# A change to a kernel

A Trainium2 kernel in raw Bass. Each change is traced through the code before it is run; then its result is given, and at the end why.

## The inputs

From the reference program:

~~~python
D_MODEL = 1024
BATCH = 1
SEQ = 1024
DEPTH = 1
GRID_W = 64
CTX_LEN = 256
HY_WIDTH = D_MODEL // 4
NA_HEAD_DIM = 64
NA_WIDTH = D_MODEL // 2
NA_HEADS = NA_WIDTH // NA_HEAD_DIM
LRU_WIDTH = D_MODEL // 4
LRU_BLOCKS = 4
MIX_WIDTH = HY_WIDTH + NA_WIDTH + LRU_WIDTH
IN_WIDTH = 3 * HY_WIDTH + 3 * NA_WIDTH + 2 * LRU_WIDTH
HY_ORDER = 2
HY_SHORT_CONV = 3
HY_BANDS = 16
HY_EMB = 2 * HY_BANDS + 1
HY_FILTER_HIDDEN = 64
HY_FAST_DECAY = 0.3
HY_SLOW_DECAY = 1.5
HY_DECAY_TARGET = 1e-2
NA_WIN_ROWS = 8
NA_WIN_COLS = 16
NA_COL_BLOCK = 16
NA_KEY_COLS = 32
LRU_CONV = 4
LRU_C = 8.0
D_FF = -(-8 * D_MODEL // (3 * 256)) * 256
RMS_EPS = 1e-6
NEG_INF = -1e30
kernel_name = 'hybrid_hyena_natten_rglru_diffusion_block'
~~~

The reference program's inputs, by name, type and shape:

~~~text
x: float32 [1, 1024, 1024]
c: float32 [1, 1024]
ctx: float32 [1, 256, 1024]
c_ctx: float32 [1024]
ada_w: float32 [1, 1024, 6144]
ada_b: float32 [1, 6144]
g_mix_pre: float32 [1, 1024]
g_mix_post: float32 [1, 1024]
g_ffn_pre: float32 [1, 1024]
g_ffn_post: float32 [1, 1024]
w_in: float32 [1, 1024, 2816]
w_out: float32 [1, 1024, 1024]
hy_conv_w: float32 [1, 3, 768]
hy_conv_b: float32 [1, 768]
hy_f_w1: float32 [1, 33, 64]
hy_f_b1: float32 [1, 64]
hy_f_w2: float32 [1, 64, 64]
hy_f_b2: float32 [1, 64]
hy_f_w3: float32 [1, 64, 1024]
hy_f_freq: float32 [1, 2, 64]
hy_bias: float32 [1, 2, 256]
na_rpb: float32 [1, 8, 15, 31]
lru_conv_w: float32 [1, 4, 256]
lru_conv_b: float32 [1, 256]
lru_wa: float32 [1, 2, 4, 64, 64]
lru_ba: float32 [1, 2, 256]
lru_wi: float32 [1, 2, 4, 64, 64]
lru_bi: float32 [1, 2, 256]
lru_lam: float32 [1, 2, 256]
ffn_w_gu: float32 [1, 1024, 5632]
ffn_w_down: float32 [1, 2816, 1024]
~~~

## The kernel

This version passes the check below. Parts that the changes do not touch are left out, as marked.

~~~python
import math
from contextlib import ExitStack
import numpy as np
import concourse.bass as bass
from concourse import mybir
F32 = mybir.dt.float32
F32R = mybir.dt.float32r
ALU = mybir.AluOpType
ACT = mybir.ActivationFunctionType
AX = mybir.AxisListType.X
ds = bass.ds
P = 128
D = 1024
SEQ = 1024
CTX = 256
KT = D // P
HALF = 512
GRID_W = 64
ROWS = SEQ // GRID_W
HY = D // 4
HEADS = 8
DH = 64
WIN_R, WIN_C = 8, 16
FF = 2816
FT = FF // P
ALL = CTX + SEQ
# ... lines 27 to 29 left out
TWO_PI_HEAD = 6.28125
TWO_PI_REST = 2.0 * math.pi - TWO_PI_HEAD
# ... lines 32 to 44 stand in the diff
M_LAST = (2, 3, 0, 1, 4, 5, 6, 7)
FEATS = (18, 19, 20, 21) + tuple(range(6)) + tuple(range(10, 18)) + tuple(range(6, 10))
# ... lines 47 to 50 left out
    for fi in range(2, len(FEATS)):
# ... lines 52 to 54 left out
FIRST = [min(j for j, job in enumerate(JOBS) if job[0] == fi) for fi in range(len(FEATS))]
LAST = [max(j for j, job in enumerate(JOBS) if job[0] == fi) for fi in range(len(FEATS))]
# ... lines 57 to 61 left out
ACT_ONLY = 20
RSQ2 = math.sqrt(0.5)
# ... lines 64 to 76 stand in the diff
    a = np.arange(P)
    th = np.stack([np.pi * (((8 * a[:, None] + b) * (2 * a[None, :] + 1)) % 4096) / 2048 for b in range(RAD)])
    ftab = np.stack([np.cos(th), -np.sin(th)], 2)
# ... lines 80 to 82 left out
    tt = t.astype(np.float32) / np.float32(SEQ)
    bands = np.arange(1, 17, dtype=np.float32)
    ang = np.float32(2 * math.pi) * tt[:, None] * bands[None, :]
    z = np.concatenate([tt[:, None], np.cos(ang), np.sin(ang)], 1).astype(np.float32).T
    deltas = np.abs(np.linspace(math.log(1e-2) / 0.3, math.log(1e-2) / 1.5, HY, dtype=np.float32))
    decay = np.exp(-tt[:, None] * deltas[None, :]).astype(np.float32)
    mask = []
    for rb, kind, _ in TABLES:
        kc0, w = KIND_COLS[kind]
        cb = (0, 1, 3)[kind]
        r, c = np.divmod(np.arange(P), 16)
        r, c = rb * 8 + r, cb * 16 + c
        r0, c0 = np.clip(r - WIN_R // 2, 0, ROWS - WIN_R), np.clip(c - WIN_C // 2, 0, GRID_W - WIN_C)
        kr, kc = 4 * rb + np.arange(KROWS), kc0 + np.arange(w)
        ok_r = (kr[None] >= r0[:, None]) & (kr[None] < r0[:, None] + WIN_R)
        ok_c = (kc[None] >= c0[:, None]) & (kc[None] < c0[:, None] + WIN_C)
        ok = (ok_r[:, :, None] & ok_c[:, None, :]).reshape(P, 3, 4, w).transpose(0, 1, 3, 2)
# ... lines 100 to 110 stand in the diff
KROWS = 12
KIND_COLS = ((0, 24), (8, 32), (40, 24))
# ... lines 113 to 130 left out
def program(nc, A, out):
    ctx = ExitStack()
    with ctx:
# ... lines 134 to 138 left out
        P_HY, P_Q, P_KV, P_XG, H_, S_, SM = 24576, 49152, 65536, 116736, 124928, 157696, 206848
        arena = nc.alloc_sbuf_tensor("arena", [P, 212832 // 4], F32)
        raw = at("raw", 0, [2, D])
        w_hi = at("w_hi", 8192, [2, D], F32R)
        w_lo = at("w_lo", 16384, [2, D], F32R)
# ... lines 144 to 149 left out
        ha_hi = at("ha_hi", H_, [KT, ALL], F32R)
        ha_lo = at("ha_lo", H_ + 40960, [KT, ALL], F32R)
        xm = at("xm", H_ + 40960, [KT, ALL])
        eo = at("eo", P_HY, [RAD, 2, 2 * HY])
        eo_lo = at("eo_lo", P_HY, [RAD, 2, 2 * HY], F32R)
        eo_hi = at("eo_hi", 57344, [RAD, 2, 2 * HY], F32R)
        kev = at("kev", 106496, [2, 2, 2 * HY])
        ktmp = at("ktmp", 122880, [2 * HY])
# ... lines 158 to 162 left out
        hb_row = [at("hb_row0", H_ + 8192, [2 * HY], F32R), at("hb_row1", H_ + 3072, [2 * HY], F32R)]
        one_row = at("one_row", H_ + 18432, [P], F32R)
# ... lines 165 to 170 left out
        h2f = at("h2f", H_ + 10240, [HALF])
        w3s = at("w3s", H_ + 12288, [2, 2, HY])
        w3eo = at("w3eo", H_ + 16384, [2, 2, HY])
# ... lines 174 to 298 left out
        ps = ctx.enter_context(nc.psum_tensor("ps", [P, 8, 512], F32))
# ... lines 300 to 306 left out
        ks_out = [sem(f"ks_out{r}") for r in range(2)]
        spec = nc.dram_tensor("spec", (2, RAD, P, 2, HY), F32, kind="Internal").ap()
        lraw_ld = [sem("lraw_ld0"), sem("lraw_ld1")]
        lfree = [sem("lfree0"), sem("lfree1")]
        lhi, llo, ljob, x_r, k_bias, e_lod, v_ed = [sem(n) for n in ("lhi", "llo", "ljob", "x_r", "k_bias", "e_lod", "v_ed")]
        kraw_ld = [sem("kraw_ld0"), sem("kraw_ld1")]
        khi, klo, kjob, kv_rd, kv_ok, k_acc, e_hi, e_lo, x_lod = [
            sem(n) for n in ("khi", "klo", "kjob", "kv_rd", "kv_ok", "k_acc", "e_hi", "e_lo", "x_lod")]
# ... lines 315 to 324 left out
        k_ps, k_abs, k_eo, k_fix, kc_ok = [sem(n) for n in ("k_ps", "k_abs", "k_eo", "k_fix", "kc_ok")]
        amix_ok = sem("amix_ok")
        x_sq, x_rs, x_sqrt, x_n, x_tp, x_mod, x_hi, x_lo = [sem("x_" + n) for n in ("sq", "rs", "sqrt", "n", "tp", "mod", "hi", "lo")]
# ... lines 328 to 341 left out
        n_rc, N_RC0 = f1_ps, 8
        n_rb, N_RB0 = f1_cp, 8
        raw2_ld, RAW2_LD0 = kspec_ld, 128
        pc_ld, PC_LD0 = g_ld, 256
        a_out, A_OUT0 = lraw_ld, 176
        a0_ld, A0_LD0 = kraw_ld, 64
        a1_ld, A1_LD0 = x_ld[2:], 16
        p1_out, P1_OUT0 = ks_out, 256
# ... lines 350 to 356 stand in the diff
        tl_ok, TL_OK0 = x_mod, 24
# ... lines 358 to 373 stand in the diff
        p1_d = nc.dram_tensor("p1_d", (FT, P, HALF), F32, kind="Internal").ap()
        cg_d = nc.dram_tensor("cg_d", (FT, P, HALF), F32, kind="Internal").ap()
# ... lines 376 to 380 left out
        w_in = A["w_in"][0].rearrange("(k p) n -> p k n", p=P)
        w_out = A["w_out"][0].rearrange("(k p) n -> p k n", p=P)
        w_gu = A["ffn_w_gu"][0].rearrange("(k p) n -> p k n", p=P)
# ... lines 384 to 392 left out
        def first_rows(o):
            first, second = (0, 8) if o else (24, 32)
# ... lines 395 to 404 left out
        def lat_pieces(j):
# ... lines 406 to 419 left out
            row, end = max(a - CTX, 0) // GRID_W, (z - CTX) // GRID_W
# ... lines 421 to 430 left out
        def value_tiles(g):
            bank = ps[:, 4 + g % 4, :]
# ... lines 433 to 449 left out
        def _(sp):
            sp.dma_start(rowsC[0:1, :].rearrange("p (a n) -> p a n", a=2), A["hy_f_b1"].unsqueeze(1).broadcast_to([1, 2, 64])).then_inc(id_ld, 16)
            sp.dma_start(rowsC[1:2, :].rearrange("p (a n) -> p a n", a=2), A["hy_f_b2"].unsqueeze(1).broadcast_to([1, 2, 64])).then_inc(id_ld, 16)
            sp.dma_start(rowsC[2:4, :].rearrange("p (a n) -> p a n", a=2), A["hy_f_freq"][0].unsqueeze(1).broadcast_to([2, 2, 64])).then_inc(id_ld, 16)
            sp.dma_start(ident[:], A["ident"]).then_inc(id_ld, 16)
# ... lines 455 to 466 left out
            sp.dma_start(selc[:], A["selc"]).then_inc(par_ld, 16)
            sp.dma_start(ones[:], A["ones"]).then_inc(par_ld, 16)
            def raw_dma(b, J, src, nk=KT, first=False):
                if not first:
                    sp.wait_ge(lo_done, J - 1)
                sp.dma_start(raw[:, b, 0:nk * P].rearrange("p (k n) -> p k n", n=P), src).then_inc(raw_ld[b], 16)
# ... lines 473 to 485 left out
            def lat_raw(fi):
                if fi >= 2:
                    sp.wait_ge(llo, fi - 1)
                f = FEATS[fi]
                sp.dma_start(raw[:, fi % 2, :].rearrange("p (k n) -> p k n", n=P), w_in[:, :, f * P:(f + 1) * P]).then_inc(lraw_ld[fi % 2], 16)
            sp.dma_start(hrow[0:1, :], A["hy_bias"].rearrange("a o c -> a (o c)")).then_inc(par_ld, 16)
# ... lines 492 to 498 stand in the diff
            k_raw(1)
            for q in range(4):
                sp.dma_start(ada0[q][:], ada[:, :, q * HALF:(q + 1) * HALF]).then_inc(mix_ld[q], 16)
            def x_dma(n):
# ... lines 503 to 514 stand in the diff
                x_dma(n)
            sp.wait_ge(k_eo, 2 * RAD)
            x_dma(9)
            sp.wait_ge(ada_mm, 2)
# ... lines 519 to 545 stand in the diff
                for d in range(2):
                    for c in range(2):
                        for e in range(2):
                            sp.dma_start(l_w[64 * e:64 * e + 64, g * 4 + d * 2 + c, :], A[name][0, d, 2 * c + e]).then_inc(lw_ld, 16)
            for fi in range(2, 4):
                lat_raw(fi)
            sp.wait_ge(rz_ld, 16)
            sp.dma_start(rpad[:, 4:19, 8:39], A["na_rpb"][0]).then_inc(rp_ld, 16)
# ... lines 554 to 563 left out
            def fft_filter(o):
                for j in range(RAD):
                    dst = kf1[:, j] if o else kf0[0][:, j] if j < 6 else kf0[1][:, j - 6]
                    sp.dma_start(dst, spec[o, j]).then_inc(kspec_ld[o], 16)
# ... lines 568 to 594 left out
            sp.dma_start(mask[:], A["mask"]).then_inc(mask_ld, 16)
# ... lines 596 to 725 left out
        def _(act):
            def split(J, half, b):
                act.wait_ge(raw_ld[b], half * 16 + 16)
                if not isinstance(J, int) or J >= 2:
                    act.wait_ge(job_done, J - 1)
                act.activation(w_hi[:, b, :], raw[:, b, :], ACT.Copy).then_inc(hi_done, 1)
# ... lines 732 to 744 left out
            act.dma_start(zf[0:33, :], A["zfeat"]).then_inc(flt_ld, 16)
            act.dma_start(w12[0:33, 0, :], A["hy_f_w1"][0]).then_inc(flt_ld, 16)
            for j in range(2):
                act.dma_start(w12[64 * j:64 * j + 64, 1, :], A["hy_f_w2"][0]).then_inc(id_ld, 16)
            for j in range(2):
                act.dma_start(w3s[64 * j:64 * j + 64].rearrange("p o x c -> p (o x c)"), A["hy_f_w3"][0]).then_inc(dec_ld, 16)
            act.dma_start(dec[:], A["decay"]).then_inc(dec_ld, 16)
            stats_dma(6)
            stats_dma(7)
            for layer, dst in ((0, h1), (1, h2f)):
# ... lines 755 to 761 left out
            act.wait_ge(lam_d, 1)
            act.activation(lam[:, 1, :], lam[:, 0, :], ACT.Exp, scale=-1.0).then_inc(lam_a, 1)
# ... lines 764 to 770 stand in the diff
            mean_square(7)
            def filter_head(k):
                act.activation(eo_hi[:, k].rearrange("p x c -> p (x c)"), eo[:, k].rearrange("p x c -> p (x c)"), ACT.Copy).then_inc(e_hi, 1)
            def magnitudes(t):
# ... lines 775 to 780 left out
                act.activation(kabs[t % 2][:], eo[:, TILE[t]], ACT.Abs).then_inc(k_abs, 1)
# ... lines 782 to 790 left out
            def mod_rows(ch):
# ... lines 792 to 796 left out
                act.activation(arow[:, ch % 2, :], ps[:, 6 - 2 * (ch % 2), :], ACT.Copy).then_inc(arow_ok, 1)
            def head_of(J):
                split(J, J // 2, J % 2)
            def normalise(n):
                if n >= 8:
                    act.wait_ge(late_ld[n - 8], 16)
                else:
                    act.wait_ge(x_ld[n % 6], 16 * (n // 6 + 1))
                act.activation(xin_all(n), xin_all(n), ACT.Copy, scale=rx[:, n:n + 1]).then_inc(x_n, 1)
            def input_heads(G, half):
                a, z = TURNS[G]
                for k in range(4 * half, 4 * half + 4):
# ... lines 809 to 818 stand in the diff
            mean_square(8)
            for n in range(4):
                mean_square(n)
            act.wait_ge(k_bias, 1)
            spectrum_copy(0)
            k_head(2)
# ... lines 825 to 830 left out
            act.activation(rx[:], rx[:], ACT.Sqrt).then_inc(x_sqrt, 1)
# ... lines 832 to 864 stand in the diff
                pieces = lat_pieces(j)
                for i, (dst, src, scale) in enumerate(pieces):
                    ins = act.activation(dst, src, ACT.Copy, scale=scale)
# ... lines 868 to 892 left out
            def channels_in(c):
                act.wait_ge(c_tp, c + 1)
                act.activation(p_hy[:, c, :], ps[:, 4 + 2 * (c % 2):6 + 2 * (c % 2), :].rearrange("p a n -> p (a n)"),
                               ACT.Copy).then_inc(c_ev, 1)
            def second_in(o, i):
# ... lines 898 to 907 stand in the diff
                act.wait_ge(ks_out[r], 256)
            def by_block(ap, rb):
                return ap[:, rb * HALF:(rb + 1) * HALF].rearrange("p (r b c) -> p b r c", b=4, c=16)
            def key_heads(hp):
# ... lines 912 to 914 left out
                act.activation(kh[b][:], p_kv[:, hp, :], ACT.Copy).then_inc(kh_ok, 1)
                for rb in range(2):
                    ins = act.activation(qh[b][:, 4 * rb:4 * rb + 4].rearrange("p b (r c) -> p b r c", c=16), by_block(p_q[:, hp, :], rb), ACT.Copy)
# ... lines 918 to 963 left out
            def mix_head(k):
                if 2 <= k < 6:
                    act.wait_ge(ot_free, 8 * (k - 1))
                act.activation(hm_hi[k][:], mix_src(k, 0), ACT.Copy).then_inc(m_hi, 1)
            for g in VALUES_ACT:
                act.wait_ge(v_tp, g + 1)
                dst, src = value_tiles(g)
                act.activation(dst, src, ACT.Copy).then_inc(v_ev, 1)
# ... lines 972 to 1118 left out
            for n, m in enumerate(M_LAST[1::2]):
# ... lines 1120 to 1123 left out
                act.activation(yd[:, m, :], ps[:, m, :], ACT.Copy).then_inc(y0_a, 1)
            def x1_columns(q):
                act.wait_ge(t_tp, q + 1)
                act.activation(x1t[:, q, :], ps[:, 4 + 2 * (q % 2):6 + 2 * (q % 2), :].rearrange("p a b -> p (a b)"), ACT.Copy).then_inc(t_ev, 1)
            def down_out(k):
# ... lines 1129 to 1134 left out
                act.activation(ydg[:, k % 2, :], ps[:, 2 + k % 2, :], ACT.Copy, scale=gffn[:, k:k + 1]).then_inc(dn_free, 1)
            act.activation(arec[:, 0, :], ones[:, 0:2], ACT.Sqrt)
            act.wait_ge(a1_lo, A1_LO0 + FT)
# ... lines 1138 to 1153 left out
        def _(pool):
            def rest(i, J0, b):
                pool.wait_ge(hi_done, i * 2 + (J0 + b + 1))
                pool.tensor_tensor(w_lo[:, b, :], raw[:, b, :], w_hi[:, b, :].bitcast(F32), ALU.subtract).then_inc(lo_done, 1)
# ... lines 1158 to 1161 left out
            def lat_rest(fi):
# ... lines 1163 to 1166 left out
                    pool.wait_ge(llo, fi)
                pool.wait_ge(lhi, fi + 1)
# ... lines 1169 to 1184 stand in the diff
            k_rest(0)
            for n, k in enumerate(TILE):
                if n not in DVE_SPLIT:
                    pool.wait_ge(k_abs, n + 1)
                    pool.wait_ge(e_hi, n + 1)
                    pool.tensor_tensor(eo_lo[:, k].rearrange("p x c -> p (x c)"), eo[:, k].rearrange("p x c -> p (x c)"),
                                       eo_hi[:, k].bitcast(F32).rearrange("p x c -> p (x c)"), ALU.subtract).then_inc(e_lo, 1)
            k_rest(1)
# ... lines 1193 to 1201 stand in the diff
            lat_rest(1)
            input_rests(2, 1)
            for fi in range(2, len(FEATS)):
                lat_rest(fi)
            def key_rests(hp):
                b = hp % 2
                pool.wait_ge(kh_ok, 2 * hp + 1)
                for a in range(0, ALL, ALL // 4):
                    part = slice(a, a + ALL // 4)
# ... lines 1211 to 1254 left out
            def pair_rest(u, r):
                src = raw2[:, u % 2, 1, HALF:D] if r == 3 else (s3, s2, s1, None, s4)[r][:]
                pool.wait_ge(wh_ok, WH_OK0 + NP * u + r + 1)
                pool.tensor_tensor(wlo[r][:], src, whi[r][:].bitcast(F32), ALU.subtract).then_inc(wl_ok, 1)
# ... lines 1259 to 1272 left out
        def _(dve):
# ... lines 1274 to 1322 left out
            def tap_rest(n):
# ... lines 1324 to 1326 left out
                dve.tensor_tensor(eo_lo[:, k].rearrange("p x c -> p (x c)"), eo[:, k].rearrange("p x c -> p (x c)"),
                                  eo_hi[:, k].bitcast(F32).rearrange("p x c -> p (x c)"), ALU.subtract).then_inc(e_lod, 1)
            def window_taps(p, x):
                dve.wait_ge(k_ps, 2 * p + x + 1)
                for e in range(2):
                    k = TILE[2 * p + e]
                    dve.tensor_tensor(eo[:, k, x].rearrange("p (o c) -> p o c", o=2),
                                      ps[:, 2 * e + x, :].rearrange("p (o c) -> p o c", o=2),
                                      dec[:, k:k + 1, :].broadcast_to([P, 2, HY]), ALU.mult).then_inc(k_eo, 1)
# ... lines 1336 to 1339 left out
            dve.nop().then_inc(lam_d, 1)
# ... lines 1341 to 1345 left out
            dve.nop().then_inc(k_fix, 1)
# ... lines 1347 to 1365 left out
            dve.wait_ge(k_eo, 4 * RAD // 2)
            link(dve.tensor_copy(one_row[0:1, :], ones[0:1, :]))
            dve.wait_ge(k_acc, RAD)
# ... lines 1369 to 1371 left out
            dve.tensor_tensor(hb_row[1][0:1, :], hrow[0:1, :], hb_row[0][0:1, :].bitcast(F32), ALU.subtract).then_inc(k_bias, 1)
            dve.tensor_scalar(nrow[0:1, :], ps[0:1, 5, :], float(SEQ), None, ALU.mult).then_inc(nrow_ok, 1)
# ... lines 1374 to 1393 left out
            def modulate(G, half):
                a, z = TURNS[G]
                cond = 0 if G else 1
                ks = range(4 * half, 4 * half + 4)
                for k in ks:
# ... lines 1399 to 1425 stand in the diff
            link(dve.tensor_scalar(amix[:], mod[:, 8:16, :], 1.0, None, ALU.add))
# ... lines 1427 to 1437 stand in the diff
                dve.wait_ge(ljob, j + 1)
                for dst, src, scale in lat_pieces(j):
                    ins = dve.tensor_scalar(dst, src, scale, None, ALU.mult)
# ... lines 1441 to 1447 stand in the diff
                link(dve.tensor_scalar(u[:], xr, w(2), colB[:, 32 + c:33 + c], ALU.mult, ALU.add))
                for k, sh in ((0, -2), (1, -1), (3, 1)):
# ... lines 1450 to 1453 left out
                dve.nop().then_inc(l_conv, 1)
            def lru_inner(c):
# ... lines 1456 to 1461 left out
                dve.nop().then_inc(l_dve, 1)
# ... lines 1463 to 1468 left out
            def lru_forward(q):
                link(dve.tensor_tensor_scan(l_h[:], l_a[0][:], l_i[0][:], 0.0, ALU.mult, ALU.add))
                dve.nop().then_inc(l_done, 1)
# ... lines 1472 to 1476 left out
            def lru_join(q, acts):
# ... lines 1478 to 1482 left out
                dve.nop().then_inc(l_done, 1)
            def short_conv(c):
# ... lines 1485 to 1492 left out
                dve.nop().then_inc(c_ok, 1)
# ... lines 1494 to 1499 left out
            def first_stage(o, lists):
                for part in range(2):
# ... lines 1502 to 1509 left out
                    dve.nop().then_inc(f1_ev, 1)
                    dve.wait_ge(dchain, link.n)
                    dve.nop().then_inc(f1_ev, 1)
            def later_stages(x, free, sign, signal=None):
# ... lines 1514 to 1528 left out
                y0, y4, A, B, S, R = a1, e0, d1, f0, d3, e1
# ... lines 1530 to 1755 left out
            def input_rests(j):
                for r in range(4):
                    dve.wait_ge(th_ok, TH_OK0 + NP * j + r + 1)
                    dve.tensor_tensor(t_lo[r][:, j, :], tsum[:, j % 2, r, :], t_hi[r][:, j, :].bitcast(F32), ALU.subtract).then_inc(tl_ok, 1)
                dve.wait_ge(th_ok, TH_OK0 + NP * j + 5)
                dve.scalar_tensor_tensor(t_lo[4][:, j, :], u1[:, 4 + j, :], mod[:, 28 + j, 0:1], t_hi[4][:, j, :].bitcast(F32),
                                         ALU.add, ALU.subtract).then_inc(tl_ok, 1)
# ... lines 1763 to 1861 left out
            dve.nop().then_inc(n_sum, 1)
# ... lines 1863 to 1868 left out
            dve.nop().then_inc(n_fin, 1)
            for k in range(1, KT - 1):
                dve.wait_ge(y_sq, k + 1)
                link(dve.tensor_tensor(nrm[:], sqf[:] if k == 1 else nrm[:], sq[:, k % 2, :], ALU.add))
                dve.nop().then_inc(y_add, 1)
# ... lines 1874 to 1883 left out
            dve.nop().then_inc(n_sum, 1)
# ... lines 1885 to 1897 left out
        def _(pe):
# ... lines 1899 to 1919 left out
            for j in range(2):
                jj = slice(64 * j, 64 * j + 64)
                ins = pe.matmul(ps[jj, 5, :], w12[jj, 1, :], h1[jj, :], start=True, stop=True)
# ... lines 1923 to 1926 left out
            def taps(p, x):
# ... lines 1928 to 1983 stand in the diff
                    pe.transpose(ps[:, 5, b:b + 1], nrow[0:1, b * P:(b + 1) * P], ident[0:1, 0:1])
# ... lines 1985 to 1998 left out
            def turn_input(G, half):
                a, z = TURNS[G]
                pe.wait_ge(amix_ok, 1)
                pe.wait_ge(x_n, z)
                for k in range(4 * half, 4 * half + 4):
                    if G or half:
                        pe.wait_ge(x_mod, KT * G + k - 3)
                    for n in range(a, z):
                        ins = pe.transpose(ps[:, 4 + k % 4, (n - a) * P:(n - a + 1) * P], xin_cols(n, k), ident[:])
                    ins.then_inc(x_tp, 1)
            pe.wait_ge(k_e, 1)
            pe.wait_ge(f_sin, 2)
            for p in range(RAD // 2):
# ... lines 2012 to 2014 left out
            for t in range(RAD // 2):
                filter_norm(t)
# ... lines 2017 to 2045 stand in the diff
                        pe.matmul(dst, w_hi[:, b, k * P:(k + 1) * P], x[:, k, a:z], start=k == 0 and n == 0, stop=False)
# ... lines 2047 to 2049 left out
                for k in range(KT):
                    ins = pe.matmul(dst, w_lo[:, b, k * P:(k + 1) * P], ha_hi[:, k, a:z], start=False, stop=k == KT - 1)
# ... lines 2052 to 2064 left out
            def turn_channels(c):
# ... lines 2066 to 2070 left out
                for t in range(RAD):
                    bank = 4 + 2 * (c % 2) + t // 4
# ... lines 2073 to 2089 left out
            def inverse(o, part, v):
                pe.wait_ge(tab_ld, 16 * (4 * o + part + 3))
                pe.wait_ge(c_ev, 6 if o else 4)
                for i in (2 * part, 2 * part + 1):
                    pe.wait_ge(v_ok, 3 * o + min(i, 2) + 1)
                    for e, b in enumerate(PAIRS[i]):
                        for r in range(2):
# ... lines 2097 to 2103 stand in the diff
                        pe.wait_ge(l_gate, 24)
                    for c in TURN_AT[j]:
# ... lines 2106 to 2108 left out
                    forward(*FORWARD_AT[j])
                if j in INVERSE_AT:
# ... lines 2111 to 2116 stand in the diff
                    lru_gates(GATES_AFTER[j])
            def scores(n):
# ... lines 2119 to 2138 left out
            for g in range(18):
# ... lines 2140 to 2143 left out
                if g - 4 in VALUES_ACT:
                    pe.wait_ge(v_ev, VALUES_ACT.index(g - 4) + 1)
                elif g >= 4:
                    pe.wait_ge(v_ed, VALUES_DVE.index(g - 4) + 1)
# ... lines 2148 to 2427 left out
~~~

## The check

Each version is built for the chip and then run in the instruction-level simulator with its race detector on. The run must end, and the outputs must be finite and agree with the reference within bounds. A version can fail by a data race, a semaphore race, a deadlock, NaN or inf, wrong values, a read of memory that it has not written, or a refusal by the build. The simulator fills memory that was never written with NaN and refuses most reads of bytes that still belong to an earlier tile.

## Change 1, to the kernel above

~~~diff
--- before.py
+++ after.py
@@ -32,13 +32,16 @@
 J_OUT, J_PRE = 0, 16
 E_OUT = 0
 RAD = 8
-TAPS = ((0, 0), (1, 2), (1, 0), (1, 3), (1, 1), (0, 3), (0, 1), (0, 2))
-TILE = tuple(4 * par + i for par, i in TAPS)
+TAPS = ((0, 0), (0, 1), (2, 0), (2, 1), (1, 0), (1, 1), (3, 0), (3, 1))
+TILE = tuple(2 * r + j for r, j in TAPS)
+PLACE, BANK = TILE + TILE[4:], (0, 0, 1, 1, 2, 2, 2, 2, 3, 3, 3, 3)
 DVE_SPLIT = (3, 6, 7)
 SQUARES = (6, 7, 8, 0, 1, 2, 3, 9, 4, 5)
-PART = (1, 0, 1, 0, 1, 0, 0, 1)
+PART = (1, 0, 1, 0)
+TABLE, ODD_TABLE, TABLE_DONE = (0, 2, 3, 5), (1, 1, 4, 4), (3, 7, 8, 11, 15, 16)
+FIRST_TILES, SECOND_TILES = ((0, 4), (7, 3)), ((2, 6), (5, 1))
 TURNS = ((0, 2), (2, 6), (6, 10))
-PLUS, MINUS = (0, 7, 1, 6), (4, 3, 5, 2)
+RESTS_POOL = ((0, 1, 2), (0, 1, 2), (0, 2))
 J_DN = J_PRE + FT
 J_D2 = J_DN + FT
 NP = 5
@@ -64,13 +67,15 @@
 def host_tables():
     t = np.arange(SEQ)
     g = np.arange(P)
-    ktab = np.zeros((P, 4, 2, 2, 4, P))
-    for m in range(4):
-        f, sign = (256 * (m // 2) + g, 1.0) if m % 2 == 0 else (256 * (m // 2) + 255 - g, -1.0)
-        for par in range(2):
-            for i in range(4):
-                th = np.pi * (((256 * i + 2 * g + par)[:, None] * (2 * f + 1)[None, :]) % 4096) / 2048
-                ktab[:, m, 0, par, i], ktab[:, m, 1, par, i] = np.cos(th), -sign * np.sin(th)
+    ktab = np.zeros((P, 6, RAD, P))
+    for m in range(2):
+        f, s = (g, -1.0) if m == 0 else (255 - g, 1.0)
+        for i, (r, j) in enumerate(TAPS):
+            th = np.pi * (((512 * j + 4 * g + r)[:, None] * (2 * f + 1)[None, :]) % 4096) / 2048
+            ktab[:, 3 * m, i], ktab[:, 3 * m + 2, i] = s * np.sin(th), np.cos(th)
+            if r % 2:
+                q = 1.0 if r == 1 else -1.0
+                ktab[:, 3 * m + 1, i - 4], ktab[:, 3 * m + 1, i] = s * q * np.cos(th), -q * np.sin(th)
     selc = np.zeros((P, 2))
     for r in range(4):
         selc[32 * r, 0], selc[32 * r + 1, 1] = 1.0, 1.0
@@ -100,11 +105,11 @@
         mask.append(np.where(ok, 0.0, NEG).reshape(P, KROWS * w))
     mask = np.concatenate(mask, 1)
     return {
-        "ktab": np.ascontiguousarray(ktab.reshape(P, 8 * SEQ).astype(np.float32)),
+        "ktab": np.ascontiguousarray(ktab.reshape(P, 6 * SEQ).astype(np.float32)),
         "selc": np.ascontiguousarray(selc.astype(np.float32)),
         "ftab": np.ascontiguousarray(ftab.reshape(P, RAD * 2 * P).astype(np.float32)),
         "itab": np.ascontiguousarray(itab.reshape(P, RAD * 2 * P).astype(np.float32)), "zfeat": np.ascontiguousarray(z),
-        "decay": np.ascontiguousarray(decay.reshape(4, P, 2, HY).transpose(1, 2, 0, 3).reshape(P, KT, HY)),
+        "decay": np.ascontiguousarray(decay.reshape(2, P, 4, HY).transpose(1, 2, 0, 3).reshape(P, KT, HY)),
         "mask": np.ascontiguousarray(mask.astype(np.float32)), "ident": np.eye(P, dtype=np.float32),
         "ones": np.ones((P, P), np.float32),
     }
@@ -350,7 +355,7 @@
         cg_out, CG_OUT0 = ada_ld, 256
         p1_ps, P1_PS0 = ljob, 54
         p1_ev, P1_EV0 = lhi, 22
-        c_eva, C_EVA0 = kv_rd, 8
+        c_eva, C_EVA0 = kv_rd, 12
         u_ok, U_OK0 = kv_ok, 8
         t_sum, T_SUM0 = k_eo, 16
         th_ok, TH_OK0 = x_hi, 24
@@ -358,16 +363,16 @@
         x1_out, X1_OUT0 = par_ld, 272
         x1_ld, X1_LD0 = flt_ld, 32
         s_ok, S_OK0 = v_ed, 12
-        wh_ok, WH_OK0 = khi, 8
-        wl_ok, WL_OK0 = klo, 8
-        prod, PROD0 = kjob, 8
+        wh_ok, WH_OK0 = khi, 6
+        wl_ok, WL_OK0 = klo, 6
+        prod, PROD0 = kjob, 16
         m_ev, M_EV0 = c_ok, 6
         gate_ok, GATE_OK0 = c_ev, 6
         a_ok, A_OK0 = tz_ok, 2
         a0_hi, A0_HI0 = e_hi, 8
         a0_lo, A0_LO0 = e_lod, 3
         a1_hi, A1_HI0 = l_gate, 24
-        a1_lo, A1_LO0 = x_lod, 12
+        a1_lo, A1_LO0 = x_lod, 8
         y0_ps, Y0_PS0 = i2_ps, 8
         y0_d, Y0_D0 = l_done, 4
         y0_a, Y0_A0 = l_act, 10
@@ -492,7 +497,7 @@
             def k_raw(n):
                 if n >= 2:
                     sp.wait_ge(klo, n - 1)
-                sp.dma_start(raw[:, n % 2, :], A["ktab"][:, (n - n % 2 + PART[n]) * SEQ:(n - n % 2 + PART[n] + 1) * SEQ]).then_inc(kraw_ld[n % 2], 16)
+                sp.dma_start(raw[:, n % 2, :], A["ktab"][:, n * SEQ:(n + 1) * SEQ]).then_inc(kraw_ld[n % 2], 16)
             sp.wait_ge(rz_ok, 1)
             sp.dma_start(rpad.rearrange("h r c -> h (r c)"), zpad[0:HEADS, :]).then_inc(rz_ld, 16)
             k_raw(0)
@@ -503,12 +508,12 @@
                 src, t = TILES[n]
                 landed = late_ld[n - 8] if n >= 8 else x_ld[n % 6]
                 sp.dma_start(xin_all(n), src[t * P:(t + 1) * P, :].rearrange("p (a c) -> p a c", a=2)).then_inc(landed, 16)
-            def spectrum_store(n):
+            def spectrum_store(n, second):
                 m, ri = n // 2, PART[n]
-                sp.wait_ge(kv_ok, n + 1)
-                for side, j in enumerate((PLUS[m], MINUS[m])):
+                sp.wait_ge(kv_ok, 2 * n + 1 + (second if n % 2 == 0 else not second))
+                for side, j in enumerate((SECOND_TILES if second else FIRST_TILES)[m]):
                     for o in range(2):
-                        sp.dma_start(spec[o, j, :, ri, :], kev[:, n % 2, side, o * HY:(o + 1) * HY]).then_inc(ks_out[n % 2], 16)
+                        sp.dma_start(spec[o, j, :, ri, :], kev[:, int(second), side, o * HY:(o + 1) * HY]).then_inc(ks_out[int(second)], 16)
             k_raw(2)
             sp.wait_ge(ada_mm, 1)
             for n in range(4):
@@ -519,27 +524,25 @@
             x_dma(4)
             x_dma(5)
             k_raw(3)
-            spectrum_store(0)
+            spectrum_store(0, False)
+            spectrum_store(0, True)
             sp.wait_ge(ada_mm, 4)
             x_dma(8)
             k_raw(4)
-            spectrum_store(1)
+            spectrum_store(1, True)
+            spectrum_store(1, False)
             k_raw(5)
-            spectrum_store(2)
-            k_raw(6)
-            spectrum_store(3)
-            k_raw(7)
+            sp.wait_ge(klo, 5)
+            lat_raw(0)
+            spectrum_store(2, False)
             sp.wait_ge(x_tp, KT)
             x_dma(6)
             x_dma(7)
-            spectrum_store(4)
-            sp.wait_ge(klo, 7)
-            lat_raw(0)
-            spectrum_store(5)
-            sp.wait_ge(klo, 8)
+            spectrum_store(2, True)
+            sp.wait_ge(klo, 6)
             lat_raw(1)
-            spectrum_store(6)
-            spectrum_store(7)
+            spectrum_store(3, True)
+            spectrum_store(3, False)
             for r in range(2):
                 sp.wait_ge(ks_out[r], 256)
             for g, name in enumerate(("lru_wa", "lru_wi")):
@@ -764,7 +767,7 @@
             def k_head(n):
                 act.wait_ge(kraw_ld[n % 2], 16 * (n // 2 + 1))
                 if n >= 2:
-                    act.wait_ge(kjob, n - 1)
+                    act.wait_ge(kjob, TABLE_DONE[n - 2])
                 act.activation(w_hi[:, n % 2, :], raw[:, n % 2, :], ACT.Copy).then_inc(khi, 1)
             k_head(0)
             mean_square(6)
@@ -809,10 +812,10 @@
                     act.wait_ge(x_mod, KT * G + k + 1)
                     act.activation(ha_hi[:, k, a * P:z * P], xm[:, k, a * P:z * P], ACT.Copy).then_inc(x_hi, 1)
             def spectrum_copy(n):
-                act.wait_ge(kjob, n + 1)
+                act.wait_ge(kjob, 4 * n + 1)
                 if n:
-                    act.wait_ge(kv_rd, n)
-                act.activation(ktmp[:], ps[:, 2 * (n % 2), :], ACT.Copy).then_inc(kc_ok, 1)
+                    act.wait_ge(kv_rd, 3 * n - (n % 2 == 0))
+                act.activation(ktmp[:], ps[:, 0, :], ACT.Copy).then_inc(kc_ok, 1)
             mod_rows(0)
             k_head(1)
             mod_rows(1)
@@ -832,33 +835,31 @@
             spectrum_copy(1)
             k_head(3)
             act.wait_ge(x_r, 1)
-            for n in range(4):
-                normalise(n)
+            normalise(0)
+            normalise(1)
+            k_head(4)
             spectrum_copy(2)
-            k_head(4)
+            normalise(2)
+            normalise(3)
             input_heads(0, 0)
+            k_head(5)
             normalise(4)
             normalise(5)
+            input_heads(0, 1)
+            normalise(8)
+            normalise(9)
             spectrum_copy(3)
-            k_head(5)
-            input_heads(0, 1)
-            spectrum_copy(4)
-            k_head(6)
             input_heads(1, 0)
             normalise(6)
             normalise(7)
-            spectrum_copy(5)
-            k_head(7)
             input_heads(1, 1)
-            normalise(8)
-            normalise(9)
             def lat_split(fi):
                 b = fi % 2
                 act.wait_ge(lraw_ld[b], 16 * (fi // 2 + 1))
                 if fi >= 2:
                     act.wait_ge(ljob, LAST[fi - 2] + 1)
                 else:
-                    act.wait_ge(kjob, 7 + fi)
+                    act.wait_ge(kjob, TABLE_DONE[4 + fi])
                 act.activation(w_hi[:, b, :], raw[:, b, :], ACT.Copy).then_inc(lhi, 1)
             def lat_out(j):
                 act.wait_ge(ljob, j + 1)
@@ -898,10 +899,8 @@
                 act.wait_ge(f1_ps, 4 * o + (4 if o and i == 2 else i + 1))
                 act.activation(rows(first_rows(o)[PAIRS[i][1]]), ps[:, 3 + (2 * i) % 6, :].rearrange("p (r c) -> p r c", r=2),
                                ACT.Copy).then_inc(f1_cp, 1)
-            spectrum_copy(6)
             lat_split(0)
             input_heads(2, 0)
-            spectrum_copy(7)
             lat_split(1)
             input_heads(2, 1)
             for r in range(2):
@@ -1169,16 +1168,17 @@
                 if fi >= 2:
                     pool.wait_ge(ljob, LAST[fi - 2] + 1)
                 else:
-                    pool.wait_ge(kjob, 7 + fi)
+                    pool.wait_ge(kjob, TABLE_DONE[4 + fi])
                 pool.tensor_tensor(w_lo[:, b, :], raw[:, b, :], w_hi[:, b, :].bitcast(F32), ALU.subtract).then_inc(llo, 1)
             def k_rest(n):
                 pool.wait_ge(khi, n + 1)
                 if n >= 2:
-                    pool.wait_ge(kjob, n - 1)
+                    pool.wait_ge(kjob, TABLE_DONE[n - 2])
                 pool.tensor_tensor(w_lo[:, n % 2, :], raw[:, n % 2, :], w_hi[:, n % 2, :].bitcast(F32), ALU.subtract).then_inc(klo, 1)
             def input_rests(G, half):
                 a, z = TURNS[G]
-                for k in range(4 * half, 4 * half + 4, 2):
+                for k in RESTS_POOL[G]:
+                    k += 4 * half
                     pool.wait_ge(x_hi, KT * G + k + 1)
                     pool.tensor_tensor(ha_lo[:, k, a * P:z * P], xm[:, k, a * P:z * P], ha_hi[:, k, a * P:z * P].bitcast(F32),
                                        ALU.subtract).then_inc(x_lo, 1)
@@ -1193,9 +1193,10 @@
             k_rest(2)
             k_rest(3)
             k_rest(4)
-            for n in range(3):
-                input_rests(n // 2, n % 2)
-                k_rest(5 + n)
+            input_rests(0, 0)
+            k_rest(5)
+            input_rests(0, 1)
+            input_rests(1, 0)
             input_rests(1, 1)
             lat_rest(0)
             input_rests(2, 0)
@@ -1399,27 +1400,49 @@
                     dve.wait_ge(x_tp, KT * G + k + 1)
                     dve.tensor_scalar(xm[:, k, a * P:z * P], ps[:, 4 + k % 4, 0:(z - a) * P], amix[:, k, cond:cond + 1],
                                       mod[:, k, cond:cond + 1], ALU.mult, ALU.add).then_inc(x_mod, 1)
-                for k in ks[1::2]:
-                    dve.wait_ge(x_hi, KT * G + k + 1)
-                    dve.tensor_tensor(ha_lo[:, k, a * P:z * P], xm[:, k, a * P:z * P],
-                                      ha_hi[:, k, a * P:z * P].bitcast(F32), ALU.subtract).then_inc(x_lod, 1)
-            def spectrum_out(n):
+            def modulate_rests(G, half):
+                a, z = TURNS[G]
+                for k in range(4):
+                    if k not in RESTS_POOL[G]:
+                        k += 4 * half
+                        dve.wait_ge(x_hi, KT * G + k + 1)
+                        dve.tensor_tensor(ha_lo[:, k, a * P:z * P], xm[:, k, a * P:z * P],
+                                          ha_hi[:, k, a * P:z * P].bitcast(F32), ALU.subtract).then_inc(x_lod, 1)
+            def even_classes(n):
                 dve.wait_ge(kc_ok, n + 1)
-                if n >= 2:
-                    dve.wait_ge(ks_out[n % 2], 64 * (n // 2))
-                dve.tensor_tensor(kev[:, n % 2, 0], ktmp[:], ps[:, 2 * (n % 2) + 1, :], ALU.add)
-                link(dve.tensor_tensor(kev[:, n % 2, 1], ktmp[:], ps[:, 2 * (n % 2) + 1, :], ALU.subtract))
+                dve.wait_ge(kjob, 4 * n + 2)
+                if n:
+                    dve.wait_ge(ks_out[0], 64 * n)
+                link(dve.tensor_tensor(kev[:, 0, 0], ktmp[:], ps[:, 1, :], ALU.add))
+                link(dve.tensor_tensor(ktmp[:], ktmp[:], ps[:, 1, :], ALU.subtract))
+                dve.nop().then_inc(kv_rd, 1)
+            def same_class(n):
+                dve.wait_ge(kjob, 4 * n + (4 if n % 2 else 3))
+                link(dve.tensor_tensor(kev[:, 0, 1], kev[:, 0, 0], ps[:, 2, :], ALU.subtract))
+                link(dve.tensor_tensor(kev[:, 0, 0], kev[:, 0, 0], ps[:, 2, :], ALU.add))
+                dve.nop().then_inc(kv_rd, 1)
+                dve.nop().then_inc(kv_ok, 1)
+            def other_class(n):
+                dve.wait_ge(kjob, 4 * n + (3 if n % 2 else 4))
+                if n:
+                    dve.wait_ge(ks_out[1], 64 * n)
+                link(dve.tensor_tensor(kev[:, 1, 0], ktmp[:], ps[:, 3, :], ALU.add))
+                link(dve.tensor_tensor(kev[:, 1, 1], ktmp[:], ps[:, 3, :], ALU.subtract))
                 dve.nop().then_inc(kv_rd, 1)
                 dve.nop().then_inc(kv_ok, 1)
             filter_scale()
-            spectrum_out(0)
+            even_classes(0)
+            same_class(0)
+            other_class(0)
             lam_series()
             dve.wait_ge(x_sq, 10)
             dve.tensor_scalar(rx[:], ssq[:], 1.0 / D, EPS, ALU.mult, ALU.add).then_inc(x_rs, 1)
             dve.wait_ge(x_sqrt, 1)
             link(dve.reciprocal(rx[:], rx[:]))
             dve.nop().then_inc(x_r, 1)
-            spectrum_out(1)
+            even_classes(1)
+            other_class(1)
+            same_class(1)
             dve.wait_ge(mod_done, 18)
             link(dve.tensor_tensor(mod[:, 0:16, :], ps[:, 7, 0:32].rearrange("p (a b) -> p a b", b=2),
                                    colA[:, 48:64].unsqueeze(2).broadcast_to([P, 16, 2]), ALU.add))
@@ -1427,11 +1450,24 @@
             link(dve.tensor_tensor(amix[:], amix[:], colA[:, 16:24].unsqueeze(2).broadcast_to([P, KT, 2]), ALU.mult))
             dve.nop().then_inc(amix_ok, 1)
             dve.nop().then_inc(mod_rd, 16)
-            spectrum_out(2)
-            for n in range(5):
-                modulate(n // 2, n % 2)
-                spectrum_out(3 + n)
+            even_classes(2)
+            modulate(0, 0)
+            same_class(2)
+            modulate_rests(0, 0)
+            modulate(0, 1)
+            other_class(2)
+            modulate_rests(0, 1)
+            modulate(1, 0)
+            even_classes(3)
+            modulate_rests(1, 0)
+            modulate(1, 1)
+            other_class(3)
+            same_class(3)
+            modulate_rests(1, 1)
+            modulate(2, 0)
+            modulate_rests(2, 0)
             modulate(2, 1)
+            modulate_rests(2, 1)
             for r in range(2):
                 dve.wait_ge(ks_out[r], 256)
             def lat_out(j):
@@ -1441,7 +1477,7 @@
                 ins.then_inc(lfree[0], 1)
             def lru_conv(c):
                 if c == 0:
-                    dve.wait_ge(x_lo, 12)
+                    dve.wait_ge(x_lo, 16)
                 dve.wait_ge(lfree[c], 3)
                 xr, u = p_kv[:, 8 + c, :], l_u[c]
                 w = lambda k: colB[:, 24 + 2 * k + c:25 + 2 * k + c]
@@ -1928,56 +1964,66 @@
                 if p:
                     pe.wait_ge(k_eo, 4 * p - 2 + 2 * x)
                 for e in range(2):
-                    par, i = TAPS[2 * p + e]
-                    jj = slice(64 * (i // 2), 64 * (i // 2) + 64)
-                    c0 = 256 * (i % 2) + par
-                    ins = pe.matmul(ps[:, 2 * e + x, :], h2f[jj, c0:c0 + 255:2], w3eo[jj, x].rearrange("p o c -> p (o c)"),
+                    r, j = TAPS[2 * p + e]
+                    jj = slice(64 * j, 64 * j + 64)
+                    ins = pe.matmul(ps[:, 2 * e + x, :], h2f[jj, r:r + 509:4], w3eo[jj, x].rearrange("p o c -> p (o c)"),
                                     start=True, stop=True)
                 ins.then_inc(k_ps, 1)
             def filter_norm(t):
                 pe.wait_ge(k_max, t + 1)
                 pe.matmul(ps[:, 5, :], ones[:], kmax[t % 4][:], start=t == 0, stop=t == RAD - 1).then_inc(k_acc, 1)
-            def spectrum(n):
-                x, r = n % 2, PART[n]
-                pe.wait_ge(khi, n + 1)
-                if n >= 2:
-                    pe.wait_ge(kv_rd, n - 1)
-                bank = lambda k: ps[:, 2 * x + k // 4, :]
-                def heads():
-                    for i, k in enumerate(TILE):
-                        if n == 0:
-                            pe.wait_ge(e_hi, i + 1)
-                        pe.matmul(bank(k), w_hi[:, x, k * P:(k + 1) * P], eo_hi[:, k, r, :], start=i < 2, stop=False)
-                    if r == 0:
-                        pe.wait_ge(k_bias, 1)
-                        for row in hb_row:
-                            pe.matmul(bank(0), one_row[0:1, :], row[0:1, :], start=False, stop=False)
-                def tap_rests(last):
-                    for i, k in enumerate(TILE):
-                        if n == 0:
-                            if i in DVE_SPLIT:
-                                pe.wait_ge(e_lod, DVE_SPLIT.index(i) + 1)
-                            else:
-                                pe.wait_ge(e_lo, i + 1 - sum(d < i for d in DVE_SPLIT))
-                        ins = pe.matmul(bank(k), w_hi[:, x, k * P:(k + 1) * P], eo_lo[:, k, r, :], start=False,
-                                        stop=last and k in (TILE[4], TILE[7]))
-                    return ins
-                def table_rests(last):
-                    pe.wait_ge(klo, n + 1)
-                    for k in TILE:
-                        ins = pe.matmul(bank(k), w_lo[:, x, k * P:(k + 1) * P], eo_hi[:, k, r, :], start=False,
-                                        stop=last and k in (TILE[4], TILE[7]))
-                    return ins
-                heads()
-                if n == 0:
-                    for t in range(RAD // 2, RAD):
-                        filter_norm(t)
-                    table_rests(False)
-                    ins = tap_rests(True)
-                else:
-                    tap_rests(False)
-                    ins = table_rests(True)
-                ins.then_inc(kjob, 1)
+            def tap_products(n, parts, w, taps_, first=False, last=False):
+                for i in parts:
+                    t = TABLE[n] if i < RAD else ODD_TABLE[n]
+                    c = i if i < RAD else i - RAD + 4 * (n % 2)
+                    ins = pe.matmul(ps[:, BANK[i], :], w[:, t % 2, c * P:(c + 1) * P], taps_[:, PLACE[i], PART[n], :],
+                                    start=first and i in (0, 2, 4, 8), stop=last and i in (1, 3, 7, 11))
+                return ins
+            def first_spectrum():
+                pe.wait_ge(khi, 1)
+                for i in range(RAD):
+                    pe.wait_ge(e_hi, i + 1)
+                    tap_products(0, (i,), w_hi, eo_hi, first=True)
+                for t in range(RAD // 2, RAD):
+                    filter_norm(t)
+                pe.wait_ge(klo, 1)
+                tap_products(0, range(RAD), w_lo, eo_hi)
+                for i in range(RAD):
+                    if i in DVE_SPLIT:
+                        pe.wait_ge(e_lod, DVE_SPLIT.index(i) + 1)
+                    else:
+                        pe.wait_ge(e_lo, i + 1 - sum(d < i for d in DVE_SPLIT))
+                    ins = tap_products(0, (i,), w_hi, eo_lo, last=True)
+                    if i in (1, 3, 7):
+                        ins.then_inc(kjob, 1)
+                other_products(0)
+            def even_products(n):
+                pe.wait_ge(khi, TABLE[n] + 1)
+                pe.wait_ge(kc_ok, n)
+                tap_products(n, (0, 1), w_hi, eo_hi, first=True)
+                if PART[n] == 0:
+                    pe.wait_ge(k_bias, 1)
+                    for row in hb_row:
+                        pe.matmul(ps[:, 0, :], one_row[0:1, :], row[0:1, :], start=False, stop=False)
+                pe.wait_ge(kv_rd, 3 * n - 2)
+                tap_products(n, (2, 3), w_hi, eo_hi, first=True)
+                tap_products(n, range(4), w_hi, eo_lo)
+                pe.wait_ge(klo, TABLE[n] + 1)
+                for c in range(2):
+                    tap_products(n, (2 * c, 2 * c + 1), w_lo, eo_hi, last=True).then_inc(kjob, 1)
+            def same_products(n):
+                pe.wait_ge(kv_rd, 3 * n - (n % 2))
+                tap_products(n, range(4, 8), w_hi, eo_hi, first=True)
+                tap_products(n, range(4, 8), w_hi, eo_lo)
+                tap_products(n, range(4, 8), w_lo, eo_hi, last=True).then_inc(kjob, 1)
+            def other_products(n):
+                pe.wait_ge(khi, ODD_TABLE[n] + 1)
+                if n:
+                    pe.wait_ge(kv_rd, 3 * n - (n % 2 == 0))
+                tap_products(n, range(8, 12), w_hi, eo_hi, first=True)
+                tap_products(n, range(8, 12), w_hi, eo_lo)
+                pe.wait_ge(klo, ODD_TABLE[n] + 1)
+                tap_products(n, range(8, 12), w_lo, eo_hi, last=True).then_inc(kjob, 1)
             def norm_columns():
                 pe.wait_ge(nrow_ok, 1)
                 for b in range(4):
@@ -2017,29 +2063,41 @@
             mod_sums(0)
             mod_sums(1)
             pe.wait_ge(k_eo, 2 * RAD)
-            spectrum(0)
+            first_spectrum()
             mod_columns(0)
             norm_columns()
             mod_columns(1)
             mod_sums(2)
             mod_sums(3)
-            spectrum(1)
+            even_products(1)
+            other_products(1)
+            same_products(1)
             mod_columns(2)
             mod_columns(3)
-            spectrum(2)
-            for n in range(5):
-                turn_input(n // 2, n % 2)
-                spectrum(3 + n)
-            turn_input(2, 1)
+            even_products(2)
+            turn_input(0, 0)
+            same_products(2)
+            turn_input(0, 1)
+            other_products(2)
+            turn_input(1, 0)
+            even_products(3)
+            turn_input(1, 1)
+            other_products(3)
+            same_products(3)
+            turn_input(2, 0)
             def lat_job(j, between=None):
                 fi, a, z = JOBS[j]
                 b = fi % 2
                 dst = ps[:, j % 2, 0:z - a]
                 if j >= 2:
                     pe.wait_ge(lfree[j % 2], j // 2)
+                elif j:
+                    pe.wait_ge(kv_rd, 10)
+                else:
+                    pe.wait_ge(kc_ok, 4)
                 if j < 6:
-                    pe.wait_ge(x_lo, 8 if z <= 6 * P else 12)
-                    pe.wait_ge(x_lod, 8 if z <= 6 * P else 12)
+                    pe.wait_ge(x_lo, 12 if z <= 6 * P else 16)
+                    pe.wait_ge(x_lod, 4 if z <= 6 * P else 8)
                 pe.wait_ge(lhi, fi + 1)
                 for k in range(KT):
                     for n, x in enumerate((ha_hi, ha_lo)):
@@ -2097,7 +2155,6 @@
                             ins = pe.matmul(ps[:, 4 + b % 4, e * HY:(e + 1) * HY], tabs[:, 2 * (i % 2) + e, r, :], fx[:, v[b][r], :],
                                             start=r == 0, stop=r == 1)
                     ins.then_inc(i2_ps, 1)
-            pe.wait_ge(kv_rd, 8)
             for j in range(len(JOBS)):
                 if j in TURN_AT:
                     if j == min(TURN_AT):
@@ -2111,6 +2168,10 @@
                     o, part = INVERSE_AT[j]
                     inverse(o, part, V_ROWS[o])
                 lat_job(j, (lambda: turn_channels(1)) if j == 22 else None)
+                if j == 0:
+                    turn_input(2, 1)
+                if j == 1:
+                    pe.wait_ge(kv_rd, 12)
                 if j in GATES_AFTER:
                     if j == 7:
                         pe.wait_ge(lw_ld, 256)
~~~

### Trace

1. Hunks in order.
 - Constants: `TAPS`, `TILE`, `PLACE`, `BANK`, `PART`, `TABLE`, `ODD_TABLE`, `TABLE_DONE`, `FIRST_TILES`, `SECOND_TILES` and `RESTS_POOL`.
 - Host: `ktab` goes from 8 tables to 6, and `decay` is reordered.
 - Semaphore bases: `C_EVA0` 12; `WH_OK0` and `WL_OK0` 6; `PROD0` 16; `A1_LO0` 8.
 - SP: `k_raw(0..5)`, and `spectrum_store(n, second)` on `ks_out` and `kev`.
 - ACT: `k_head`, `spectrum_copy` into `ktmp` from bank 0, and a new order.
 - Pool: `k_rest` and `input_rests`.
 - DVE: `even_classes`, `same_class`, `other_class`, `modulate_rests`.
 - PE: products in banks 0 to 3, with new waits at the first `lat_job`.

2. Tables. Taps t = 512j+4g+r match `h2f[jj, r:r+509:4]` (last column r+508 ≤ 511). `decay.reshape(2,P,4,HY).transpose(1,2,0,3)` gives index 2r+j, equal to `TILE`. Sine tables are 0 and 3, cosine tables 2 and 5, odd tables 1 and 4. For n=0 the odd columns are `i - RAD` = 0..3 (cosine with sign s·q). For n=1 they are 4..7 (−q·sin). The host writes both in those places.

3. `kjob` counts. n=0 gives 1,2,3 at i=1,3,7 and 4 from `other_products(0)`. n=1: even 5,6, other 7, same 8. n=2: 9,10, same 11, other 12. n=3: 13,14, other 15, same 16. Last uses of tables 0..5 are therefore 3, 7, 8, 11, 15, 16, exactly `TABLE_DONE`. Are `w_hi` and `w_lo` overwritten early? `k_head(5)` and `k_rest(5)` wait 11 and `lat_split(0)` waits 15, so no. `PROD0` is 16, correct.

4. `kv_rd` counts. n=0: even 1, same 2, other 3. n=1: even 4, other 5, same 6. n=2: 7, same 8, other 9. n=3: 10, other 11, same 12.
 - Bank 0: `kc_ok, n` follows ACT's read.
 - Bank 1: `3 * n - 2` = 1, 4, 7, the even reads.
 - Bank 2: `3 * n - (n % 2)` = 2, 6, 8, the same reads.
 - Bank 3: 3, 5, 9, the other reads.
 - `ktmp`: `spectrum_copy` waits 3, 5, 9, again after `other_class`.

 At the lat jobs bank 0 waits `kc_ok, 4`, bank 1 waits `kv_rd, 10`, and 12 follows job 1. No bank is shared by two engines unordered here.

5. Stores. `kv_ok` rises by two per n. `2 * n + 1 + ...` gives n=0: 1 then 2; n=1: True 3, False 4; n=2: False 5, True 6; n=3: True 7, False 8. This agrees with the DVE order. Each `ks_out[r]` gets four DMAs of 16 per n, reaching 256, so the final waits and `P1_OUT0` hold. DVE waits 64n before rewriting `kev`, which counts every store in flight on that buffer.

6. Bias rows. `hb_row0` is H_+8192..10240, `hb_row1` H_+3072..5120, and `one_row` starts at H_+18432. In `ha_hi` (5120 bytes per k) these are columns 768 and up, written only by G=2. Could `input_heads(2, 0)` overwrite them before `even_products(3)`? It follows `lat_split(0)`, which waits `kjob` 15, past 14. Ordered.

7. Input counts. Pool adds 3 four times and 2 twice, so `x_lo` is 16. DVE adds 1 four times and 2 twice, so `x_lod` is 8. After groups 0 and 1 they are 12 and 4, as `lat_job` waits. `turn_input(2, 1)` now follows job 0. Job 0 then must have z ≤ 768; the `JOBS` lines are left out, so this is not decided.

8. Progress through the interleaving. SP reaches `x_dma(6)` after `kv_ok` 5, which needs PE `same_products(2)`, after `turn_input(0, 0)` only. ACT `k_head(5)` waits 11, and its earlier `input_heads(0, 0)` needs DVE `modulate(0, 0)`, which precedes `same_class(2)`. `spectrum_copy(3)` needs `kjob` 13 and `kv_rd` 9, both obtainable before DVE's `even_classes(3)`. `normalise(6)` needs `x_dma(6)`, already reachable. No cycle appears in this part.

9. Reused semaphores. Every alias carries the earlier total as its base.
 - `khi` and `klo` end at 6: bases 6, updated.
 - `kjob` 16, `kv_rd` 12, `kv_ok` 8: correct.
 - `x_lod` 8: updated.
 - `e_lod` 3 and `e_hi` 8: unchanged and right.
 - `kraw_ld`: the unchanged line reads `a0_ld, A0_LD0 = kraw_ld, 64`.

 Before, `k_raw` ran for n=0..7, four loads per buffer, 4·16 = 64, matching the base. Now n=0..5 gives three loads per buffer, 3·16 = 48. The line lies before the hunk starting at 350 and no hunk edits it.

10. Could something else supply the missing 16? The printed increments of `kraw_ld` come only from `k_raw`. The old value 64 equals exactly the four loads, leaving no room for another contributor. The companion bases check the convention: `RAW2_LD0` 128 = 8·16 for `kspec_ld`, and `A_OUT0` 176 = 11·16 for the 22 feature loads. So the base is a count of prior increments.

11. Consequence. The `a0_ld` users are left out. With the base as offset, a wait after the m-th reuse load asks for 64+16m while the semaphore holds 48+16m. The last such wait on each semaphore asks for 16 more than will ever arrive. If the next load is gated by the consumer's progress, the stop comes sooner. The direction matters: a base that is too high cannot let a reader pass early, so this gives a stall, not stale data. The Trainium skill describes a DMA's completion as a total increment of 16, so nothing else fills the gap.

12. Weighing. The banks, the `kev` and `ktmp` handovers, and the table buffers all close on printed waits. The one mismatch is `A0_LD0` = 64 against a real 48, met late in the kernel on every schedule. The forecast is a hang at a wait on `a0_ld`. What remains uncertain is that the waits themselves are not printed.

Verdict before the run: it deadlocks (chance of passing: 5 in 100).

### Result

The version deadlocked.

~~~text
DeadlockException: Deadlock detected!
simulate(): machine quiescent with 21 timeline(s) still parked — deadlock:
  core 0 I-1079: parked on SemWait { wait: SyncWait { sync_type: semaphore, id: 134, ant_name: Some("e_lod"), wait_mode: sem_ge_imm, wait_value: Some(4), wait_reg: None }, receive_overhead_ns: 0 }
  core 0 I-13224: parked on SemWait { wait: SyncWait { sync_type: semaphore, id: 134, ant_name: Some("e_lod"), wait_mode: sem_ge_imm, wait_value: Some(4), wait_reg: None }, receive_overhead_ns: 12 }
  core 0 I-2981: parked on SemWait { wait: SyncWait { sync_type: semaphore, id: 136, ant_name: Some("kraw_ld0"), wait_mode: sem_ge_imm, wait_value: Some(80), wait_reg: None }, receive_overhead_ns: 8 }
  core 0 I-3850: parked on SemWait { wait: SyncWait { sync_type: semaphore, id: 102, ant_name: Some("hi_done"), wait_mode: sem_ge_imm, wait_value: Some(41), wait_reg: None }, receive_overhead_ns: 35 }
[cut]
~~~

## Trying a fix

Step 9 found it. I-2981 waits for `kraw_ld0` at 80, which is `A0_LD0` 64 + 16, while 48 + 16 = 64 is supplied. The two `e_lod` waits for 4, `A0_LO0` + 1, are likely downstream. The message is cut; the base must become 48.

~~~diff
--- before.py
+++ after.py
@@ -350,5 +350,5 @@
         pc_ld, PC_LD0 = g_ld, 256
         a_out, A_OUT0 = lraw_ld, 176
-        a0_ld, A0_LD0 = kraw_ld, 64
+        a0_ld, A0_LD0 = kraw_ld, 48
         a1_ld, A1_LD0 = x_ld[2:], 16
         p1_out, P1_OUT0 = ks_out, 256
~~~

Each `kraw_ld` semaphore receives three table loads, so 48 is the exact earlier total and the first reuse load brings 64, as the wait then asks. The other printed bases agree with their new totals. The remaining risk is a second stale base in a left-out line, or a late fault beyond the stalled point. The run got past the spectrum and the lat jobs, it seems, so a pass is likely. Chance of passing: 85 in 100.

The patched version passed the check.

The run shows that the version with base 48 passes the check where base 64 deadlocked; the patched version was not run on a chip. The patch cures the fault: it corrects a count, adds no order and gives up no overlap or part of the change. The printed code shows no other stale base. The forecast's "got past the spectrum and the lat jobs, it seems" and the cause's "likely downstream" rested partly on left-out lines.

## Why change 1 failed

The rule comes from the code: a reused semaphore's base must equal the increments already made under its first name. The Trainium skill's DMA page gives 16 per completed DMA under such a completion increment. Before the change `k_raw` ran eight times, four loads per semaphore, so the untouched base was right. A chip would hang too (not run), since nothing printed supplies the missing 16.

The trace in hindsight. The forecast was right. Steps 9 to 11 decided it, and the passing run with only the base changed bears them out.

Step 9 opens falsely: "Every alias carries the earlier total as its base"; `kraw_ld` does not, as that step then finds. Step 8 names only `kv_ok` 5 for `x_dma(6)` and leaves out a wait; `sp.wait_ge(x_tp, KT)` stands before it and needs 8, hence `turn_input(0, 1)` as well. No cycle follows from that.

Step 11 rested on left-out waits; the result fits the offset form. Step 7 left the `JOBS` widths open; the patched version, with the same order, settles that for the check.

To carry over. When a change alters how much is added, by DMAs or by engine instructions, to a semaphore that is later reused under another name with a base, recount that total per semaphore and compare it with every base, including those in lines the diff does not touch.
